# A change to a kernel

A Trainium2 kernel in Tile. Each change is traced through the code before it is run; then its result is given, and at the end why.

## The inputs

From the reference program:

~~~python
D_MODEL = 1024
BATCH = 1
SEQ = 512
DEPTH = 1
CHUNK = 64
MIX_WIDTH = D_MODEL
CONV_WIDTH = MIX_WIDTH // 2
CONV_HEADS = 8
CONV_K = 3
POOL_WIDTH = MIX_WIDTH - CONV_WIDTH
POOL_WINDOWS = (2, 4, 8, 16)
POOL_GROUPS = len(POOL_WINDOWS)
POOL_GW = POOL_WIDTH // POOL_GROUPS
IN_PROJ = 3 * CONV_WIDTH + POOL_WIDTH
N_GROUPS = 4
EXPERTS_PER_GROUP = 8
TOP_K_EXPERTS = 2
D_EXPERT = D_MODEL // 4
PLE_DIM = 256
LN_EPS = 1e-5
DEEPNORM_ALPHA = (2.0 * DEPTH) ** 0.25
DEEPNORM_BETA = (8.0 * DEPTH) ** -0.25
kernel_name = "hybrid_conv_pool_hmoe_deepnorm_block"
_drawn_inputs = setup_inputs
def setup_inputs(seed: int = 0) -> dict:
    key = jax.random.key(seed)
    ks = jax.random.split(key, 26)
    f32 = jnp.float32
    nrm = lambda k, shape, s: (jax.random.normal(k, shape, f32) * s)
    E = EXPERTS_PER_GROUP
    return {
        "x": nrm(ks[0], (BATCH, SEQ, D_MODEL), 1.0),
        "p": nrm(ks[1], (DEPTH, BATCH, SEQ, PLE_DIM), 1.0),
        "ln_in_g": 1.0 + nrm(ks[2], (D_MODEL,), 0.02),
        "ln_in_b": nrm(ks[3], (D_MODEL,), 0.02),
        "w_in": nrm(ks[4], (DEPTH, D_MODEL, IN_PROJ), D_MODEL ** -0.5),
        "conv_w": nrm(ks[5], (DEPTH, CONV_K, CONV_WIDTH), CONV_K ** -0.5),
        "conv_b": nrm(ks[6], (DEPTH, CONV_WIDTH), 0.02),
        "pool_w": nrm(ks[7], (DEPTH, POOL_GROUPS, POOL_GW, POOL_GW), POOL_GW ** -0.5),
        "pool_scale": 1.0 + nrm(ks[8], (DEPTH, POOL_WIDTH), 0.02),
        "w_out": nrm(ks[9], (DEPTH, MIX_WIDTH, D_MODEL), MIX_WIDTH ** -0.5 * DEEPNORM_BETA),
        "ln1_g": 1.0 + nrm(ks[10], (DEPTH, D_MODEL), 0.02),
        "ln1_b": nrm(ks[11], (DEPTH, D_MODEL), 0.02),
        "w_rg": nrm(ks[12], (DEPTH, D_MODEL, N_GROUPS), D_MODEL ** -0.5),
        "b_rg": nrm(ks[13], (DEPTH, N_GROUPS), 0.01),
        "w_re": nrm(ks[14], (DEPTH, N_GROUPS, D_MODEL, E), D_MODEL ** -0.5),
        "b_re": nrm(ks[15], (DEPTH, N_GROUPS, E), 0.01),
        "w_gate": nrm(ks[16], (DEPTH, N_GROUPS, E, D_MODEL, D_EXPERT), D_MODEL ** -0.5),
        "w_up": nrm(ks[17], (DEPTH, N_GROUPS, E, D_MODEL, D_EXPERT), D_MODEL ** -0.5),
        "w_down": nrm(ks[18], (DEPTH, N_GROUPS, E, D_EXPERT, D_MODEL), D_EXPERT ** -0.5 * DEEPNORM_BETA),
        "w_pg": nrm(ks[19], (DEPTH, D_MODEL, D_MODEL), D_MODEL ** -0.5),
        "b_pg": nrm(ks[20], (DEPTH, D_MODEL), 0.02),
        "w_ple": nrm(ks[21], (DEPTH, PLE_DIM, D_MODEL), PLE_DIM ** -0.5 * DEEPNORM_BETA),
        "ln2_g": 1.0 + nrm(ks[22], (DEPTH, D_MODEL), 0.02),
        "ln2_b": nrm(ks[23], (DEPTH, D_MODEL), 0.02),
    }
def setup_inputs(seed=0):
    import zlib
    import numpy as np
    out = dict(_drawn_inputs(seed))
    spreads = {}
    factors = {'conv_b': 5.587,
     'pool_scale': 6.178,
     'b_rg': 31.277,
     'b_re': 17.923,
     'b_pg': 29.514,
     'ln2_g': 8.036,
     'ln2_b': 8.24,
     'ln_in_b': 3.905}
    for name, (base, spread) in spreads.items():
        noise = np.random.default_rng([zlib.crc32(name.encode()), seed]).standard_normal(out[name].shape)
        drawn = base * np.exp(spread * noise) if base else spread * noise
        out[name] = __import__('jax').numpy.asarray(drawn.astype(out[name].dtype))
    for name, factor in factors.items():
        out[name] = (out[name] * factor).astype(out[name].dtype)
    return out
~~~

## The kernel

This version passes the check below.

~~~python
import numpy as np
from contextlib import ExitStack
import concourse.bass as bass
import concourse.tile as tile
from concourse import mybir
from concourse.bass import ds
from concourse._compat import with_exitstack
F32 = mybir.dt.float32
F32R = mybir.dt.float32r
BF16 = mybir.dt.bfloat16
F16 = mybir.dt.float16
U32 = mybir.dt.uint32
I32 = mybir.dt.int32
AF = mybir.ActivationFunctionType
OP = mybir.AluOpType
AX = mybir.AxisListType
PSUM = bass.MemoryType.PSUM
DRAM = bass.MemoryType.DRAM
P = 128
T = 512
NC = T // P
D = 1024
KD = D // P
E = 32
EPG = 8
NG = 4
F = 256
CK = 3
WINDOWS = (2, 4, 8, 16)
ALPHA = 2.0 ** 0.25
EPS = 1e-5
NST = 4
SEQ = 'qhpqhpqpppp'
_Q = [tuple((18 + 4 * i + j, 32) for j in range(4)) for i in range(3)]
_H = [((4, 96), (30, 32)), ((5, 96), (31, 32))]
_P = [((6 + 2 * i, 64), (7 + 2 * i, 64)) for i in range(6)]
ORDER_S = [((0, 64), (1, 64)), ((2, 64), (3, 64))] + [{"q": _Q, "h": _H, "p": _P}[k].pop(0) for k in SEQ]
def _layout():
    slots, cap, g0 = [], {}, {}
    def slot(*lanes):
        s = len(slots)
        q, out = 0, []
        for r, w in lanes:
            cap[r], g0[r] = w, s * P + q
            while w:
                m = 64 if (w >= 64 and q % 64 == 0) else 32
                out.append((q, m, r))
                q += m
                w -= m
        slots.append(out)
    for lanes in ORDER_S:
        slot(*lanes)
    return slots, [cap[r] for r in range(E)], [g0[r] for r in range(E)]
SLOTS, CAP, G0 = _layout()
NS = len(SLOTS)
NOV = 8
_c = {}
_n = 0
for _name, _w in (("ident", 128), ("lg", 8), ("lb", 8), ("l1g", 8), ("l1b", 8),
                  ("cw", 12), ("cb", 4), ("psc", 4), ("rcnt", 16), ("rb", 40),
                  ("keyrow", 32), ("keycol", 1), ("ecol", 1), ("g0col", 1), ("endcol", 1), ("capcol", 1),
                  ("tok1", 4), ("utri", 128), ("iota", 512)):
    _c[_name] = slice(_n, _n + _w)
    _n += _w
NPAR = _n
NPA = _c["lb"].stop
ROWS = ("ln_in_g", "ln_in_b", "ln1_g", "ln1_b", "ln2_g", "ln2_b", "b_pg")
BIG = 8192.0
def _host(I):
    f = lambda k: np.ascontiguousarray(np.asarray(I[k]))
    par = np.zeros((P, NPAR), np.float32)
    t = np.arange(P)
    par[:, _c["ident"]] = np.eye(P)
    par[:, _c["utri"]] = t[:, None] < t[None, :]
    par[:, _c["iota"]] = np.arange(512)
    par[:, _c["tok1"]] = t[:, None] + 1 + 128 * np.arange(4)
    for k, n in (("lg", "ln_in_g"), ("lb", "ln_in_b"), ("l1g", "ln1_g"), ("l1b", "ln1_b")):
        par[:, _c[k]] = f(n).reshape(8, P).T
    par[:, _c["cw"]] = f("conv_w")[0].reshape(CK, 4, P).transpose(2, 0, 1).reshape(P, 12)
    par[:, _c["cb"]] = f("conv_b")[0].reshape(4, P).T
    par[:, _c["psc"]] = f("pool_scale")[0].reshape(4, P).T
    par[:, _c["rcnt"]] = 1.0 / np.arange(1, 17)
    par[:, _c["rb"]] = np.concatenate([f("b_rg").reshape(-1), np.full(4, -3e38), f("b_re").reshape(-1)])
    key = np.array([2.0 ** 23 - 2.0 ** 16 * e if e < NST else 32 - e for e in range(E)])
    par[:, _c["keyrow"]] = key
    par[:E, _c["keycol"]] = key[:, None]
    par[:E, _c["ecol"]] = np.arange(E)[:, None]
    par[:E, _c["g0col"]] = np.array(G0)[:, None]
    par[:E, _c["capcol"]] = np.array(CAP)[:, None]
    par[:E, _c["endcol"]] = np.array(G0)[:, None] + np.array(CAP)[:, None]
    rows = np.stack([f(k).reshape(-1) for k in ROWS])
    kp = lambda a, n: a.reshape(a.shape[0] // P, P, n).transpose(1, 0, 2)
    blk = lambda a, n: np.stack([kp(a[:, j:j + n], n) for j in range(0, a.shape[1], n)])
    wr = np.concatenate([f("w_rg")[0], np.zeros((D, 4), np.float32)] + [f("w_re")[0][g] for g in range(NG)], axis=1)
    gu = np.concatenate([f("w_gate")[0].reshape(E, D, F), f("w_up")[0].reshape(E, D, F)], axis=2)
    wx = np.empty((E, 3, P, 2048), np.float32)
    wx[:, :2] = gu.reshape(E, 2, 4, P, 512).transpose(0, 1, 3, 2, 4).reshape(E, 2, P, 2048)
    wx[:, 2] = f("w_down")[0].reshape(E, 2, P, D).transpose(0, 2, 1, 3).reshape(E, P, 2048)
    win = blk(f("w_in")[0], 128)
    return {
        "x": f("x")[0],
        "par": par,
        "rows": rows,
        "pT": kp(f("p")[0, 0].T, T),
        "win": win.reshape(8, 2, P, D).transpose(0, 2, 1, 3),
        "wout": blk(f("w_out")[0], 256),
        "wpg": blk(f("w_pg")[0], 512).reshape(2, P, 2, 2048).transpose(0, 2, 1, 3),
        "wple": blk(f("w_ple")[0], 512),
        "wr": kp(wr, 40),
        "poolw": f("pool_w")[0].transpose(1, 0, 2),
        "wx": wx,
    }
@with_exitstack
def block_kernel(ctx: ExitStack, tc: tile.TileContext, I, out):
    nc = tc.nc
    V, A, G, PE, SP = nc.vector, nc.scalar, nc.gpsimd, nc.tensor, nc.sync
    const = ctx.enter_context(tc.tile_pool(name="const", bufs=1))
    p1 = ctx.enter_context(tc.tile_pool(name="p1", bufs=1))
    small = ctx.enter_context(tc.tile_pool(name="small", bufs=1))
    ps = ctx.enter_context(tc.tile_pool(name="ps", bufs=1, space=PSUM))
    dram = ctx.enter_context(tc.tile_pool(name="dram", bufs=1, space=DRAM))
    ctx.enter_context(tc.manual_schedule())
    _pi = [0]
    banks = {"u": [0, 1, 2, 3], "t": [4, 5, 6, 7]}
    def pst(tag, nm="", shape=(P, 512), dt=F32):
        _pi[0] += 1
        banks[tag].append(banks[tag].pop(0))
        return ps.tile(list(shape), dt, tag=f"b{banks[tag][-1]}", name=f"{tag}{_pi[0]}_{nm}")
    def sm(nm, *shape, dt=F32, tag=None, bufs=1):
        return small.tile([P, *shape], dt, tag=tag or nm, bufs=bufs, name=nm)
    def s32(nm, *shape, dt=F32):
        return small.tile([E, *shape], dt, tag=nm, name=nm)
    def tmp(tag, bufs, shape, nm, dt=F32):
        return p1.tile(shape, dt, tag=tag, bufs=bufs, name=nm)
    par = const.tile([P, NPAR], F32, name="par")
    C = {k: par[:, v] for k, v in _c.items()}
    idn = C["ident"]
    tok = const.tile([P, NC, D], F32, name="tok")
    wrt = const.tile([P, KD, 40], F32, name="wrt")
    ob = const.tile([P, P], BF16, name="ob")
    ub = const.tile([P, P], BF16, name="ub")
    onf = const.tile([P, P], F32, name="onf")
    eps_t = const.tile([P, 1], F32, name="eps_t")
    h1d = dram.tile([1 + T, D], F32, name="h1d")
    SLOT = {}
    def mm3(o, lh, ll, rh, rl, start, stop):
        PE.matmul(o, lh, rh, start=start, stop=False)
        PE.matmul(o, lh, rl, start=False, stop=False)
        PE.matmul(o, ll, rh, start=False, stop=stop)
    stt_, mvt, rst, nmt = {}, {}, {}, {}
    def ln_part(key, src, h, n=2):
        if h == 0:
            stt_[key] = sm(f"st{key}", n, 6, tag=f"st{n}", bufs=4)
        V.bn_stats(stt_[key][:, h, :], src[:, h * (D // n):(h + 1) * (D // n)])
    def ln_var(key):
        mvt[key] = sm(f"mv{key}", 2, tag="mv", bufs=4)
        V.bn_aggr(mvt[key], stt_[key])
        rst[key] = sm(f"rs{key}", 1, tag="rs", bufs=4)
        A.activation(rst[key], mvt[key][:, 1:2], AF.Sqrt, bias=eps_t)
    def ln_rs(key):
        V.reciprocal(rst[key], rst[key])
    def ln_nm(key):
        nmt[key] = sm(f"nm{key}", 1, tag="nm", bufs=4)
        V.tensor_scalar(nmt[key], mvt[key][:, 0:1], rst[key], -1.0, OP.mult, OP.mult)
    raws, wsp = {}, {}
    def load_raw(n, parts=1):
        raws[n] = tmp(f"raw{n % 2}", 1, [P, 2, D], f"raw_{n}")
        if n < 8:
            src = I["win"][ORDER[n]]
        else:
            src = I["wout"][n - 8].rearrange("p (j k) n -> p j (k n)", j=2)
        for j in range(parts):
            js = slice(j * 2 // parts, (j + 1) * 2 // parts)
            SP.dma_start(raws[n][:, js, :], src[:, js, :])
    def split(n, js=(0, 1), eng=None):
        if n not in wsp:
            if n < 10:
                t = [tmp(f"wsp{2 * (n % 2) + i}", 1, [P, 2, D], f"ws_{n}_{i}", F32R) for i in range(2)]
                wsp[n] = [[t[i][:, j, :] for j in range(2)] for i in range(2)]
            else:
                t = tmp(("xa", "xb")[n - 10], 1, [P, 2, D], f"ws_{n}_1", F32R)
                wsp[n] = [[tmp(f"x{2 * (n - 10) + j}", 1, [P, D], f"ws_{n}_0{j}", F32R) for j in range(2)],
                          [t[:, j, :] for j in range(2)]]
        h, l = wsp[n]
        for j in js:
            A.copy(h[j], raws[n][:, j, :])
            (eng or V).tensor_sub(l[j], raws[n][:, j, :], h[j].bitcast(F32))
    ORDER = [4, 2, 0, 6, 7, 5, 3, 1]
    SP.dma_start(tok[:, 0, :], I["x"][0:P])
    SP.dma_start(tok[:, 1, :], I["x"][P:2 * P])
    SP.dma_start(par[:, 0:NPA], I["par"][:, 0:NPA])
    raws[0] = tmp("raw0", 1, [P, 2, D], "raw_0")
    SP.dma_start(tok[:, 2, :], I["x"][2 * P:3 * P])
    SP.dma_start(raws[0][:, 0, :], I["win"][ORDER[0]][:, 0, :])
    SP.dma_start(tok[:, 3, :], I["x"][3 * P:4 * P])
    SP.dma_start(raws[0][:, 1, :], I["win"][ORDER[0]][:, 1, :])
    load_raw(1)
    SP.dma_start(par[:, NPA:], I["par"][:, NPA:])
    mx = tmp("mx", 1, [P, 2080], "mx")
    fy = [mx[:, 0:T], mx[:, T:2 * T]]
    cz, poolw = mx[:, 1024:1026 + T], mx[:, 1540:2052].rearrange("p (g n) -> p g n", g=4)
    oqm, oqb = mx[:, 1024:1536].bitcast(F16), mx[:, 1540:2052].bitcast(BF16)
    SP.dma_start(poolw, I["poolw"])
    bc = tmp("bc", 1, [P, 2, D], "bc0")
    for j in range(2):
        SP.dma_start(bc[:, j, :], I["rows"][j:j + 1].broadcast_to([P, D]))
    SP.dma_start(wrt, I["wr"])
    G.memset(eps_t, EPS)
    G.memset(ob, 1.0)
    G.memset(onf, 1.0)
    warm = sm("warm", 1)
    A.activation(warm, eps_t, AF.Sqrt)
    wps = pst("u", "warm")
    for _ in range(WARM):
        PE.matmul(wps[:, 0:P], ob, ob, start=True, stop=True)
    hTh2 = [tmp(f"x{i}", 1, [P, 2, T], f"hTh{i}", F32R) for i in range(4)]
    hTl4 = [tmp(("xa", "xb")[i], 1, [P, 4, T], f"hTl{i}", F32R) for i in range(2)]
    hTl2 = [hTl4[i // 2][:, 2 * (i % 2):2 * (i % 2) + 2, :] for i in range(4)]
    hTh, hTl = [t[:, k, :] for t in hTh2 for k in range(2)], [t[:, k, :] for t in hTl2 for k in range(2)]
    hps = {}
    def norm0(c):
        if c < 2:
            A.activation(tok[:, c, :], tok[:, c, :], AF.Identity, bias=nmt[c], scale=rst[c])
        else:
            G.tensor_scalar(tok[:, c, :], tok[:, c, :], rst[c], nmt[c], OP.mult, OP.add)
    def tr0(half):
        hps[half] = [pst("t", f"h{half}") for _ in range(4)]
        for c in range(2):
            for k in range(KD):
                PE.transpose(hps[half][k // 2][:, (k % 2) * 256 + c * P:(k % 2) * 256 + (c + 1) * P],
                             tok[:, 2 * half + c, k * P:(k + 1) * P], idn)
    fulls = {}
    def full0(half, kk):
        fulls[half, kk] = tmp(("cv", "ct")[kk % 2], 2, [P, 2, 256], f"full{half}{kk}")
        for i in range(2):
            src, dst = hps[half][kk][:, i * 256:(i + 1) * 256], fulls[half, kk][:, i, :]
            g, b = C["lg"][:, 2 * kk + i:2 * kk + i + 1], C["lb"][:, 2 * kk + i:2 * kk + i + 1]
            if i == 0:
                A.activation(dst, src, AF.Identity, bias=b, scale=g)
            else:
                V.tensor_scalar(dst, src, g, b, OP.mult, OP.add)
    def split0(half, kk):
        sl = slice(half * 256, half * 256 + 256)
        A.copy(hTh2[kk][:, :, sl], fulls[half, kk])
        (G if kk % 2 else V).tensor_sub(hTl2[kk][:, :, sl], fulls[half, kk], hTh2[kk][:, :, sl].bitcast(F32))
    ups = {}
    def umm(n, j, half, ks):
        if (n, j) not in ups:
            ups[n, j] = pst("u", f"u{n}{j}")
        o = ups[n, j]
        ns = slice(0, 512) if half is None else slice(half * 256, half * 256 + 256)
        h, l = wsp[n]
        for k in ks:
            kn = slice(k * P, (k + 1) * P)
            mm3(o[:, ns], h[j][:, kn], l[j][:, kn], hTh[k][:, ns], hTl[k][:, ns], k == 0, k == KD - 1)
    ln_part(0, tok[:, 0, :], 0)
    ln_part(0, tok[:, 0, :], 1)
    ln_var(0)
    ln_part(1, tok[:, 1, :], 0)
    ln_rs(0)
    ln_nm(0)
    norm0(0)
    ln_part(1, tok[:, 1, :], 1)
    ln_var(1)
    ln_part(2, tok[:, 2, :], 0)
    ln_rs(1)
    ln_nm(1)
    norm0(1)
    ln_part(2, tok[:, 2, :], 1)
    ln_var(2)
    ln_rs(2)
    ln_nm(2)
    norm0(2)
    tr0(0)
    split(0, (0,))
    full0(0, 0)
    full0(0, 1)
    split0(0, 0)
    ln_part(3, tok[:, 3, :], 0)
    full0(0, 2)
    split0(0, 1)
    ln_part(3, tok[:, 3, :], 1)
    ln_var(3)
    full0(0, 3)
    split0(0, 2)
    ln_rs(3)
    ln_nm(3)
    split0(0, 3)
    norm0(3)
    umm(0, 0, 0, range(KD))
    split(0, (1,))
    umm(0, 1, 0, range(KD))
    tr0(1)
    split(1, (0,))
    umm(1, 0, 0, range(KD))
    full0(1, 0)
    full0(1, 1)
    split(1, (1,), G)
    split0(1, 0)
    full0(1, 2)
    split0(1, 1)
    full0(1, 3)
    split0(1, 2)
    split0(1, 3)
    umm(1, 1, 0, range(KD))
    load_raw(2)
    load_raw(3)
    for j in range(2):
        umm(0, j, 1, range(KD))
    yTh = [tmp(f"yh{i}", 1, [P, KD, 256], f"yTh{i}", F32R) for i in range(2)]
    yTl = [tmp(f"yl{i}", 1, [P, KD, 256], f"yTl{i}", F32R) for i in range(2)]
    def put_y(k, full):
        for i in range(2):
            f = full[:, i * 256:(i + 1) * 256]
            A.copy(yTh[i][:, k, :], f)
            V.tensor_sub(yTl[i][:, k, :], f, yTh[i][:, k, :].bitcast(F32))
    pm = {}
    def pool_a(g, u):
        w = WINDOWS[g]
        v = tmp("vp", 1, [P, 16 + T], f"vp{g}")
        V.memset(v[:, 0:16], 0.0)
        A.copy(v[:, 16:], u)
        s, sh = v, 1
        while sh < w:
            s2 = tmp("sp", 2, [P, 16 + T], f"sp{g}_{sh}")
            lo_ = 2 * sh - 1
            V.tensor_add(s2[:, lo_:], s[:, lo_:], s[:, lo_ - sh:16 + T - sh])
            s, sh = s2, sh * 2
        m = tmp("ct", 2, [P, T], f"pm{g}")
        V.scalar_tensor_tensor(m, s[:, 16:], 1.0 / w, v[:, 16:], OP.mult, OP.subtract)
        hd = sm(f"hd{g}", 16, tag="hd", bufs=2)
        V.tensor_mul(hd[:, 0:w - 1], s[:, 16:16 + w - 1], C["rcnt"][:, 0:w - 1])
        V.tensor_sub(m[:, 0:w - 1], hd[:, 0:w - 1], v[:, 16:16 + w - 1])
        pm[g] = m
    def pool_b(g):
        o = pst("t", f"pw{g}")
        PE.matmul(o, poolw[:, g, :], pm[g], start=True, stop=True)
        fy.reverse()
        full = fy[0]
        V.tensor_scalar_mul(full, o, C["psc"][:, g:g + 1])
        put_y(4 + g, full)
    vbuf, zbuf = {}, {}
    def conv_epi(b, i, u):
        if b >= 4:
            v = tmp("cv", 2, [P, T], f"cv{i}")
            A.copy(v, u)
            vbuf[i] = v
        elif b >= 2:
            z = cz
            V.memset(z[:, 0:2], 0.0)
            V.tensor_mul(z[:, 2:], u, vbuf[i])
            t = tmp("ct", 2, [P, T], f"ct{i}")
            cw = lambda k: C["cw"][:, k * 4 + i:k * 4 + i + 1]
            V.tensor_scalar(t, z[:, 0:T], cw(0), C["cb"][:, i:i + 1], OP.mult, OP.add)
            for k in (1, 2):
                V.scalar_tensor_tensor(t, z[:, k:k + T], cw(k), t, OP.mult, OP.add)
            zbuf[i] = t
        else:
            fy.reverse()
            full = fy[0]
            V.tensor_mul(full, u, zbuf[i])
            put_y(i, full)
    for j in range(2):
        z = tmp("rw", 2, [1, 512], f"zero{j}")
        G.memset(z, 0.0)
        G.dma_start(h1d[0:1, j * 512:(j + 1) * 512], z)
    def residual0():
        for j in range(2):
            A.mul(bc[:, j, :], bc[:, j, :], ALPHA)
        for c in range(NC):
            G.tensor_mul(tok[:, c, :], tok[:, c, :], bc[:, 0, :])
            G.tensor_add(tok[:, c, :], tok[:, c, :], bc[:, 1, :])
        bc1 = tmp("bc", 1, [P, 2, D], "bc1")
        for j in range(2):
            SP.dma_start(bc1[:, j, :], I["rows"][2 + j:3 + j].broadcast_to([P, D]))
        return bc1
    wrg, rbb = const.tile([P, KD, 40], F32, name="wrg"), const.tile([P, 40], F32, name="rbb")
    b1r = {}
    def router_prep(kk):
        for k in range(4 * kk, 4 * kk + 4):
            G.tensor_scalar(wrg[:, k, :], wrt[:, k, :], C["l1g"][:, k:k + 1], 0.0, OP.mult, OP.add)
            b1r[k] = tmp("full", 4, [P, P], f"b1r{k}")
            G.tensor_scalar(b1r[k], onf, C["l1b"][:, k:k + 1], 0.0, OP.mult, OP.add)
    def router_bias(kk):
        if kk == 0:
            b1r["p"] = pst("t", "rb")
        for k in range(4 * kk, 4 * kk + 4):
            PE.matmul(b1r["p"][:, 0:40], b1r[k], wrt[:, k, :], start=(k == 0), stop=(k == KD - 1))
        if kk == 1:
            V.tensor_tensor(rbb, b1r["p"][:, 0:40], C["rb"], OP.add)
    ple = {}
    def ple_loads():
        ple["pT"] = [tmp(("vp", "pm")[k], 1, [P, T], f"pT{k}") for k in range(2)]
        for k in range(2):
            SP.dma_start(ple["pT"][k], I["pT"][:, k, :])
        for h in range(2):
            r = tmp("rw", 2, [1, 512], f"bpg{h}")
            SP.dma_start(r, I["rows"][6:7, h * 512:(h + 1) * 512])
            ple["b", h] = r
    def ple_loads2(h):
        ple["w", h] = [tmp("sp", 2, [P, 512], f"wple{h}{k}") for k in range(2)]
        for k in range(2):
            SP.dma_start(ple["w", h][k], I["wple"][h][:, k, :])
    pend = []
    for n in range(8):
        b = ORDER[n]
        for j in range(2):
            if n == 1:
                umm(n, j, 1, range(KD))
            elif n > 1:
                umm(n, j, None, range(KD))
            while pend and (n >= 6 or len(pend) > 1):
                pend.pop(0)()
            if j == 0 and n >= 1:
                split(n + 1, (0,))
                split(n + 1, (1,), G if n < 3 else V)
                load_raw(n + 3)
            u = ups[n, j]
            if b >= 6:
                g = 2 * (b - 6) + j
                pool_a(g, u)
                pend.append(lambda g=g: pool_b(g))
            else:
                conv_epi(b, 2 * (b % 2) + j, u)
        if n in (2, 4):
            router_prep(n // 2 - 1)
        if n == 2:
            bc1 = residual0()
        if n in (4, 6):
            router_bias(n // 2 - 2)
        if n == 5:
            ple_loads()
            ple_loads2(0)
    pieces = [("pg", 0, 0), ("pg", 0, 1)]
    for s, lanes in enumerate(SLOTS):
        rs = list(dict.fromkeys(r for _, _, r in lanes))
        for j in range(3):
            pieces += [("x", r, j) for r in rs]
        if s == PG1_AFTER:
            pieces += [("pg", 1, 0), ("pg", 1, 1)]
    free = ["ra0"]
    W = {}
    regs = {}
    clk, ready = {"pe": 0.0, "dma": -2.0}, {}
    def pump(n=99, eng=SP):
        while free and pieces and n:
            n -= 1
            kind, r, j = pieces[0]
            if kind == "x" and r >= NST and "eid" not in regs:
                return
            pieces.pop(0)
            tag = free.pop(0)
            w = tmp(tag, 1, [P, 2048], f"w_{kind}{r}_{j}")
            if kind == "pg":
                eng.dma_start(w, I["wpg"][r, j])
            elif r < NST:
                eng.dma_start(w, I["wx"][r, j])
            else:
                if r not in regs:
                    regs[r] = SP.value_load(regs["eid"][r:r + 1, 0:1], min_val=0, max_val=E - 1)
                SP.dma_start(w, I["wx"][ds(regs[r], 1), j].rearrange("o p n -> p (o n)"))
            if "eid" in regs:
                clk["dma"] = max(clk["dma"], clk["pe"] + 1.5) + 2.92
            W[kind, r, j] = (w, tag)
            ready[kind, r, j] = clk["dma"] + 2.0
    bc2, ytags = [], []
    def done(*keys):
        for k in keys:
            tag = W.pop(k)[1]
            if tag == "bc" and len(pieces) < 16:
                bc2.append(tmp("bc", 1, [P, 2, D], "bc2"))
            elif k[0] == "x" and not ytags:
                ytags.append(tag)
            else:
                free.append(tag)
        pump()
    lrow = {}
    def last_load():
        for i, tag in enumerate(("vp", "pm", "sp", "sp")):
            lrow[i] = tmp(tag, 2 if tag == "sp" else 1, [1, 512], f"row2{i}")
            SP.dma_start(lrow[i], I["rows"][4 + i // 2:5 + i // 2, (i % 2) * 512:(i % 2) * 512 + 512])
    def last_rows():
        if not bc2:
            bc2.append(tmp("bc", 1, [P, 2, D], "bc2"))
        for i in range(4):
            G.partition_broadcast(bc2[0][:, i // 2, (i % 2) * 512:(i % 2) * 512 + 512], lrow[i])
    h1T = tmp("h1T", 1, [P, KD, T], "h1T")
    korder = [0, 1, 4, 5, 6, 7, 2, 3]
    def wout(c, j, mid=None):
        o = pst("u", f"o{c}{j}")
        h, l = wsp[8 + j]
        i, cs = c // 2, slice((c % 2) * P, (c % 2 + 1) * P)
        for n, k in enumerate(korder):
            if mid and n == 2:
                mid()
            kn = slice((k % 4) * 256, (k % 4 + 1) * 256)
            mm3(o[:, 0:256], yTh[i][:, k, cs], yTl[i][:, k, cs], h[k // 4][:, kn], l[k // 4][:, kn], n == 0, n == KD - 1)
        js = slice(j * 256, (j + 1) * 256)
        def add():
            V.tensor_add(tok[:, c, js], tok[:, c, js], o[:, 0:256])
            ln_part(f"1{c}", tok[:, c, :], j, 4)
        return add
    def ln1(c):
        key = f"1{c}"
        ln_var(key)
        ln_rs(key)
        for h in range(2):
            hs = slice(h * 512, (h + 1) * 512)
            V.tensor_scalar(tok[:, c, hs], tok[:, c, hs], mvt[key][:, 0:1], rst[key], OP.subtract, OP.mult)
    xnT = {}
    def tr1(c):
        for kk in range(2):
            pt = pst("t", f"tr{c}{kk}")
            for k in range(4):
                PE.transpose(pt[:, k * P:(k + 1) * P], tok[:, c, (4 * kk + k) * P:(4 * kk + k + 1) * P], idn)
            xnT[c, kk] = fy[kk].rearrange("p (k t) -> p k t", t=P)
            (A.copy if kk == 0 else V.tensor_copy)(xnT[c, kk], pt.rearrange("p (k t) -> p k t", t=P))
    def h1t(c):
        for k in range(KD):
            A.activation(h1T[:, k, c * P:(c + 1) * P], xnT[c, k // 4][:, k % 4, :], AF.Identity,
                         bias=C["l1b"][:, k:k + 1], scale=C["l1g"][:, k:k + 1])
    def affine1(c, eng=G):
        G.tensor_mul(tok[:, c, :], tok[:, c, :], bc1[:, 0, :])
        G.tensor_add(tok[:, c, :], tok[:, c, :], bc1[:, 1, :])
        eng.dma_start(h1d[1 + c * P:1 + (c + 1) * P, :], tok[:, c, :])
    def scale1(c):
        G.tensor_scalar(tok[:, c, :], tok[:, c, :], ALPHA, 0.0, OP.mult, OP.add)
    L = sm("L", NC, 40)
    mg, me = sm("mg", NC, 8), sm("me", NC, EPG)
    A12 = sm("A12", 2, NC, E)
    Ab = sm("Ab", NC, E, dt=BF16)
    rps = {}
    def router(c):
        rps[c] = pst("t", f"lg{c}")
        for k in range(KD):
            PE.matmul(rps[c][:, 0:40], xnT[c, k // 4][:, k % 4, :], wrg[:, k, :], start=(k == 0), stop=(k == KD - 1))
    def route(c):
        V.tensor_tensor(L[:, c, :], rps[c][:, 0:40], rbb, OP.add)
        ig, ie = sm("ig", 8, dt=U32), sm("ie", EPG, dt=U32)
        og, sel, es, oe = sm("og", NG), sm("sel", NG, EPG), sm("es", EPG), sm("oe", 2, EPG)
        V.max(mg[:, c, :], L[:, c, 0:8])
        V.max_index(ig, mg[:, c, :], L[:, c, 0:8])
        V.tensor_tensor(og, C["iota"][:, 0:NG], ig[:, 0:1].broadcast_to([P, NG]), OP.is_equal)
        ogb = og.unsqueeze(2).broadcast_to([P, NG, EPG])
        V.tensor_tensor(sel, L[:, c, 8:].rearrange("p (g e) -> p g e", g=NG), ogb, OP.mult)
        V.tensor_reduce(es, sel.rearrange("p g e -> p e g"), AX.X, OP.add)
        V.max(me[:, c, :], es)
        V.max_index(ie, me[:, c, :], es)
        V.tensor_tensor(oe, C["iota"][:, 0:EPG].unsqueeze(1).broadcast_to([P, 2, EPG]),
                        ie[:, 0:2].unsqueeze(2).broadcast_to([P, 2, EPG]), OP.is_equal)
        V.tensor_tensor(A12[:, :, c, :].rearrange("p i (g e) -> p i g e", g=NG),
                        ogb.unsqueeze(1).broadcast_to([P, 2, NG, EPG]),
                        oe.unsqueeze(2).broadcast_to([P, 2, NG, EPG]), OP.mult)
        V.tensor_tensor(Ab[:, c, :], A12[:, 0, c, :], A12[:, 1, c, :], OP.add)
    quanta, hold = [], []
    def ple_unit(h, c, tag):
        cs, hs = slice(c * P, (c + 1) * P), slice(h * 512, (h + 1) * 512)
        st = {}
        def gate(k):
            if k == 0:
                st["g"], st["e"] = pst(tag, f"pg{h}{c}"), pst(tag, f"pe{h}{c}")
            PE.matmul(st["g"], h1T[:, k, cs], W["pg", h, k // 4][0][:, (k % 4) * 512:(k % 4 + 1) * 512],
                      start=(k == 0), stop=False)
            if k == KD - 1:
                PE.matmul(st["g"], onf[0:1, :], ple["b", h], start=False, stop=True)
                st["s"] = tmp("ct", 2, [P, T], f"sgp{h}{c}")
                A.activation(st["s"], st["g"], AF.Sigmoid)
        def emb(k):
            PE.matmul(st["e"], ple["pT"][k][:, cs], ple["w", h][k], start=(k == 0), stop=(k == 1))
            if k == 1:
                def add():
                    V.tensor_mul(st["s"], st["e"], st["s"])
                    G.tensor_add(tok[:, c, hs], tok[:, c, hs], st["s"])
                if hold:
                    hold.append(add)
                else:
                    add()
                if c == NC - 1:
                    done(("pg", h, 0), ("pg", h, 1))
                    if h == 0:
                        ple_loads2(1)
        quanta.extend([lambda k=k: gate(k) for k in range(KD)] + [lambda k=k: emb(k) for k in range(2)])
    def there():
        return quanta and (len(quanta) > 40 or (("pg", 1, 1) in W and ready["pg", 1, 1] < clk["pe"]))
    def fill(n):
        while n > 0 and quanta and (n > 50 or there()):
            quanta.pop(0)()
            clk["pe"] += 0.86
            n -= 1
    def fill_until(*keys):
        t, n = max(ready[k] for k in keys), 0
        while there() and clk["pe"] + 0.86 * LEAN < t and n < MAXF:
            fill(1)
            n += 1
        clk["pe"] = max(clk["pe"], t)
    adds = [wout(c, 0) for c in range(NC)]
    split(9)
    load_raw(11)
    for a in adds:
        a()
    split(10)
    split(11)
    free += ["raw0", "raw1", "wsp0", "wsp1"]
    pump()
    G.tensor_copy(ub, C["utri"])
    g0r, endr = s32("g0r", P, dt=BF16), s32("endr", P, dt=BF16)
    G.tensor_scalar(g0r, ob[0:E, :], C["g0col"][0:E, :], None, OP.mult)
    G.tensor_scalar(endr, ob[0:E, :], C["endcol"][0:E, :], None, OP.mult)
    for c in range(NC):
        wout(c, 1)()
    free += ["wsp2", "wsp3"]
    pump()
    for c in range(NC):
        wout(c, 2)()
        if c:
            tr1(c - 1)
            affine1(c - 1)
        add = wout(c, 3, (lambda: router(2)) if c == 3 else None)
        if c == 3:
            route(2)
            h1t(2)
        add()
        ln1(c)
        if c in (1, 2):
            router(c - 1)
            route(c - 1)
            h1t(c - 1)
        if c == 1:
            free += ["yh0", "yl0"]
            pump()
        if c > 1:
            scale1(c - 2)
    free += ["xa", "xb", "yh1", "yl1"]
    pump(PUMPS[0])
    hold.append(None)
    banks.update({"t": [4, 5], "q": [6, 7], "g": [0], "u": [1, 2, 3], "z": [6, 7, 3, 0, 1, 2, 4, 5]})
    for h in range(2):
        for c in range(NC):
            ple_unit(h, c, "q")
    fill(FILL[0])
    tr1(3)
    affine1(3, A)
    free.append("bc")
    pump(PUMPS[1], A)
    fill(FILL[1])
    router(3)
    fill(FILL[2])
    route(3)
    cnp = pst("t", "cnt")
    for c in range(NC):
        PE.matmul(cnp[0:E, 0:E], ob[:, 0:E], Ab[:, c, :], start=(c == 0), stop=(c == NC - 1))
    for c in range(NC):
        PE.matmul(cnp[0:E, E:E + 1], Ab[:, c, :], ob[:, 0:1], start=(c == 0), stop=(c == NC - 1))
    kr, kc, cnt = s32("kr", E), s32("kc", 1), s32("cnt", 1)
    V.scalar_tensor_tensor(kr, cnp[0:E, 0:E], 64.0, C["keyrow"][0:E, :], OP.mult, OP.add)
    V.scalar_tensor_tensor(kc, cnp[0:E, E:E + 1], 64.0, C["keycol"][0:E, :], OP.mult, OP.add)
    cmp = s32("cmp", E, dt=BF16)
    V.tensor_scalar(cmp, kr, kc, None, OP.is_lt)
    V.tensor_copy(cnt, cnp[0:E, E:E + 1])
    rkp = pst("t", "rank")
    PE.matmul(rkp[0:E, 0:E], ob[0:E, 0:E], cmp, start=True, stop=True)
    roT = s32("roT", E, dt=BF16)
    V.tensor_scalar(roT, rkp[0:E, 0:E], C["ecol"][0:E, :], None, OP.is_equal)
    et, ef = s32("et", E), s32("ef", 1)
    V.tensor_tensor(et, roT, C["iota"][0:E, 0:E], OP.mult)
    V.tensor_reduce(ef, et, AX.X, OP.add)
    fill(FILL[3])
    enp = pst("t", "ends")
    PE.matmul(enp[:, 0:E], endr, roT, start=True, stop=True)
    ends = sm("ends", E)
    V.tensor_copy(ends, enp[:, 0:E])
    pos = pst("t", "pos")
    pos3 = pos[:, 0:NC * E].rearrange("p (c e) -> p c e", e=E)
    for c in range(NC):
        for c2 in range(c + 1):
            PE.matmul(pos3[:, c, :], ob if c2 < c else ub, Ab[:, c2, :], start=(c2 == 0), stop=False)
        PE.matmul(pos3[:, c, :], g0r, roT, start=False, stop=True)
    fill(FILL[4])
    def bcE(a):
        return a.unsqueeze(1).broadcast_to([P, NC, E])
    gp = sm("gp", NC, E)
    V.tensor_tensor(gp, pos3, bcE(ends), OP.is_ge)
    V.scalar_tensor_tensor(gp, gp, BIG, pos3, OP.mult, OP.add)
    gq = sm("gq", 2 * NC, E)
    def lists(gp, iotas, ns, nm, oq):
        V.tensor_tensor(gq.rearrange("p (i c) e -> p i c e", i=2), A12,
                        gp.unsqueeze(1).broadcast_to([P, 2, NC, E]), OP.mult)
        gi, si = sm("gi", 2 * NC, 1, dt=I32), sm("si", 2 * NC, 1, dt=I32)
        with nc.allow_low_precision(reason="whole numbers"):
            V.tensor_reduce(gi, gq, AX.X, OP.add)
        V.tensor_scalar(si, gi, 7, None, OP.arith_shift_right)
        V.tensor_scalar(gi, gi, 127, None, OP.bitwise_and)
        oq = oq.rearrange("p (a q) -> p a q", q=P)
        V.tensor_tensor(oq, C["iota"][:, 0:P].unsqueeze(1).broadcast_to([P, 2 * NC, P]),
                        gi.broadcast_to([P, 2 * NC, P]), OP.is_equal)
        osl = sm("osl", 2 * NC, ns, dt=F16, tag="osl")
        V.tensor_tensor(osl, iotas.unsqueeze(1).broadcast_to([P, 2 * NC, ns]),
                        si.broadcast_to([P, 2 * NC, ns]), OP.is_equal)
        r = sm("r0", 2, NC, ns, dt=F16)
        V.tensor_tensor(r, osl.rearrange("p (i c) s -> p i c s", i=2),
                        C["tok1"].unsqueeze(1).unsqueeze(3).broadcast_to([P, 2, NC, ns]), OP.mult)
        tp = pst("t", f"tab{nm}")
        for a in range(2 * NC):
            PE.matmul(tp[:, 0:ns], oq[:, a, :], r[:, a // NC, a % NC, :], start=(a == 0), stop=(a == 2 * NC - 1))
        idx, tkf = sm("idx" + nm, ns, dt=I32), sm("tkf" + nm, ns)
        V.tensor_copy(idx, tp[:, 0:ns])
        V.tensor_scalar(tkf, tp[:, 0:ns], -1.0, None, OP.add)
        return oq, osl, idx, tkf
    def slot_weights(oq, osl, ns, nm, ob_):
        tp = pst("t", f"wt{nm}")
        ob_ = ob_.rearrange("p (a q) -> p a q", q=P)
        V.tensor_copy(ob_, oq)
        for j in range(3):
            r3 = sm(f"r3{j}", 2 * NC, ns, dt=BF16, tag=f"r{(j + 1) % 3}")
            V.tensor_tensor(r3, osl, wparts[j].rearrange("p i c -> p (i c)").unsqueeze(2).broadcast_to(
                [P, 2 * NC, ns]), OP.mult)
            for a in range(2 * NC):
                PE.matmul(tp[:, 0:ns], ob_[:, a, :], r3[:, a, :], start=(j == 0 and a == 0),
                          stop=(j == 2 and a == 2 * NC - 1))
        wsl = sm("wsl" + nm, ns)
        V.tensor_copy(wsl, tp[:, 0:ns])
        return wsl
    xgs, xTs, gps, ohs, acts, aTs, ys = {}, {}, {}, {}, {}, {}, {}
    def gather(s, idx, i, dst=None):
        xgs[s] = tmp(f"x{s % 2}", 1, [P, D], f"xg{s}") if dst is None else dst
        clk["dma"] += 1.46
        G.indirect_dma_start(out=xgs[s], out_offset=None, in_=h1d,
                             in_offset=bass.IndirectOffsetOnAxis(ap=idx[:, i:i + 1], axis=0),
                             bounds_check=T, oob_is_err=False)
    def xtr(s, dst=None):
        xTs[s] = tmp(f"x{2 + s % 2}", 1, [P, KD, P], f"xT{s}") if dst is None else dst
        for kk in range(2):
            pt = pst("t", f"xt{s}{kk}")
            for k in range(4):
                PE.transpose(pt[:, k * P:(k + 1) * P], xgs[s][:, (4 * kk + k) * P:(4 * kk + k + 1) * P], idn)
            A.copy(xTs[s][:, 4 * kk:4 * kk + 4, :], pt.rearrange("p (k t) -> p k t", t=P))
    def gate_up(s, lanes, kh):
        if kh == 0:
            gps[s] = pst("g" if s < NS else "q", f"gu{s}")
        g = gps[s]
        for k in range(4 * kh, 4 * kh + 4):
            for q, m, r in lanes:
                PE.matmul(g[q:q + m, :], xTs[s][:, k, q:q + m],
                          W["x", r, kh][0][:, (k % 4) * 512:(k % 4 + 1) * 512],
                          start=(k == 0), stop=(k == KD - 1), tile_position=(0, q))
        clk["pe"] += 3.45
        done(*[("x", r, kh) for r in dict.fromkeys(r for _, _, r in lanes)])
    def act(s, wsl, tkf, i, oh=None):
        g = gps[s]
        sa = tmp("ct", 2, [P, 2, F], f"sa{s}")
        A.activation(sa[:, 0, :], g[:, 0:F], AF.Sigmoid)
        V.tensor_mul(sa[:, 0, :], g[:, 0:F], sa[:, 0, :])
        V.scalar_tensor_tensor(sa[:, 1, :], g[:, F:2 * F], wsl[:, i:i + 1], sa[:, 0, :], OP.mult, OP.mult)
        acts[s] = sa
        ohs[s] = tmp("cv", 2, [P, T], f"oh{s}", F32R) if oh is None else oh
        V.tensor_scalar(ohs[s], C["iota"], tkf[:, i:i + 1], None, OP.is_equal)
    def atr(s):
        pt = pst("t", f"at{s}")
        for c in range(2):
            PE.transpose(pt[:, c * P:(c + 1) * P], acts[s][:, 1, c * P:(c + 1) * P], idn)
        aTs[s] = tmp("full", 4, [P, 2, P], f"aT{s}")
        A.copy(aTs[s], pt[:, 0:2 * P].rearrange("p (c t) -> p c t", t=P))
    def down(s, lanes, y2=None):
        if y2 is None:
            y2 = tmp(ytags[0], 1, [P, 2, D], f"y{s}", F32R)
        yh, yl = y2[:, 0, :], y2[:, 1, :]
        for h in range(2):
            y = pst("t" if s == NS - 1 else "u", f"y{s}{h}")
            hs = slice(h * 512, (h + 1) * 512)
            for c in range(2):
                for q, m, r in lanes:
                    PE.matmul(y[q:q + m, :], aTs[s][:, c, q:q + m],
                              W["x", r, 2][0][:, c * D + h * 512:c * D + (h + 1) * 512],
                              start=(c == 0), stop=(c == 1), tile_position=(0, q))
            if s == NS - 1 and h == 1:
                last_add(ZO[0], 0)
                residual(ZO[2])
            A.copy(yh[:, hs], y)
            V.tensor_sub(yl[:, hs], y, yh[:, hs].bitcast(F32))
            ys[s] = (yh, yl)
        clk["pe"] += 3.6
        done(*[("x", r, 2) for r in dict.fromkeys(r for _, _, r in lanes)])
    def scatter(s, cs=range(NC)):
        yh, yl = ys[s]
        for c in cs:
            for h in range(2):
                hs = slice(h * 512, (h + 1) * 512)
                o = pst("u", f"sc{s}{c}{h}")
                PE.matmul(o, ohs[s][:, c * P:(c + 1) * P], yh[:, hs], start=True, stop=False)
                PE.matmul(o, ohs[s][:, c * P:(c + 1) * P], yl[:, hs], start=False, stop=True)
                V.tensor_add(tok[:, c, hs], tok[:, c, hs], o)
            clk["pe"] += 0.88
    oq, osl, idx, tkf = lists(gp, C["iota"][:, 0:NS], NS, "m", oqm)
    gather(0, idx, 0)
    gather(1, idx, 1)
    eid = s32("eid", 1, dt=I32)
    G.tensor_copy(eid, ef)
    A.copy(warm[0:E, :], ef)
    pump(99, A)
    regs["eid"] = eid
    pump()
    scale1(2)
    scale1(3)
    gx, wt, dd, dn = sm("gx", NC, NG), sm("wt", 2, NC), sm("dd", NC, 1), sm("dn", NC, 1)
    gsum = sm("gsum", NC, 1)
    V.tensor_tensor(gx, L[:, :, 0:NG], mg[:, :, 0:1].broadcast_to([P, NC, NG]), OP.subtract)
    V.tensor_tensor(dd, me[:, :, 1:2], me[:, :, 0:1], OP.subtract)
    A.activation(gx, gx, AF.Exp)
    A.activation(dd, dd, AF.Exp)
    V.tensor_reduce(gsum, gx, AX.X, OP.add)
    V.reciprocal(gsum, gsum)
    V.tensor_scalar(dn, dd, 1.0, None, OP.add)
    V.reciprocal(dn, dn)
    V.tensor_tensor(dn, dn, gsum, OP.mult)
    V.tensor_copy(wt[:, 0, :].unsqueeze(2), dn)
    V.tensor_tensor(wt[:, 1, :].unsqueeze(2), dd, dn, OP.mult)
    wparts = [sm(f"wp{j}", 2, NC, dt=BF16) for j in range(3)]
    for j in range(3):
        V.tensor_copy(wparts[j], wt)
        if j < 2:
            V.tensor_tensor(wt, wt, wparts[j], OP.subtract)
    for add in hold[1:]:
        add()
    hold.clear()
    fill(FILL[5])
    xtr(0)
    gate_up(0, SLOTS[0], 0)
    wsl = slot_weights(oq, osl, NS, "m", oqb)
    gate_up(0, SLOTS[0], 1)
    h1t(3)
    free.append("mx")
    pump()
    ov, ui, u = s32("ov", 1), s32("ui", 1, dt=I32), s32("u", 1, dt=BF16)
    nov_t = small.tile([1, 1], I32, tag="nov", name="nov")
    def units():
        capp, capb = pst("t", "cap"), s32("capb", 1, dt=BF16)
        V.tensor_copy(capb, C["capcol"][0:E, :])
        PE.matmul(capp[0:E, 0:1], roT, capb, start=True, stop=True)
        V.tensor_tensor(ov, cnt, capp[0:E, 0:1], OP.subtract)
        V.tensor_scalar(ui, ov, 0.0, 31.0, OP.max, OP.add)
        V.tensor_scalar(ui, ui, 5, None, OP.arith_shift_right)
        V.tensor_copy(u, ui)
    def units_sum():
        nvp = pst("t", "nov")
        PE.matmul(nvp[0:1, 0:1], u, ob[0:E, 0:1], start=True, stop=True)
        V.tensor_copy(nov_t, nvp[0:1, 0:1])
    def overflow():
        nov = nc.values_load(nov_t[0:1, 0:1], min_val=0, max_val=E)
        with tc.If(nov > 0):
            ocp, orp, eop = pst("t", "offc"), pst("t", "offr"), pst("u", "eov")
            scr, xgT = [tmp(free.pop(0), 1, [P, 2048], nm) for nm in ("scr", "xgT")]
            oho = tmp("rw", 2, [P, T], "oho", F32R)
            y2o = tmp(free.pop(0), 1, [P, 2, D], "y2o", F32R)
            fa, fb = scr[:, 0:512], scr[0:E, 512:640].bitcast(BF16)
            base, go = fa[:, 0:E], fa[:, P:P + NC * E].rearrange("p (c e) -> p c e", e=E)
            ur, om, om2 = fb[:, 0:P], fb[:, P:P + E], fb[:, P + E:P + 2 * E]
            off, offe, ec = s32("off", 1), s32("offe", 1), s32("ec", 1, dt=BF16)
            PE.matmul(ocp[0:E, 0:1], ub[0:E, 0:E], u, start=True, stop=True)
            V.tensor_copy(off, ocp[0:E, 0:1])
            V.tensor_tensor(offe, off, u, OP.add)
            V.tensor_scalar(om, C["iota"][0:E, 0:E], off, None, OP.is_ge)
            V.tensor_scalar(om2, C["iota"][0:E, 0:E], offe, None, OP.is_lt)
            V.tensor_tensor(om, om, om2, OP.mult)
            V.tensor_copy(ec, C["ecol"][0:E, :])
            PE.matmul(eop[0:E, 0:1], om, ec, start=True, stop=True)
            eov = s32("eov", 1, dt=I32)
            V.tensor_copy(eov, eop[0:E, 0:1])
            V.tensor_copy(ur, u.broadcast_to([E, P]))
            PE.matmul(orp[:, 0:E], ur, ub[0:E, 0:E], start=True, stop=True)
            V.scalar_tensor_tensor(base, orp[:, 0:E], 32.0, ends, OP.mult, OP.subtract)
            V.tensor_scalar(go, gp, BIG, 2.0 * BIG, OP.is_lt, OP.mult)
            V.tensor_tensor(go, go, gp, OP.add)
            V.tensor_tensor(go, go, bcE(base), OP.add)
            V.tensor_scalar(go, go, -BIG, None, OP.add)
            oqo, oslo, idxo, tkfo = lists(go, C["iota"][:, 0:NOV], NOV, "o", scr[:, 1024:1536].bitcast(F16))
            wslo = slot_weights(oqo, oslo, NOV, "o", scr[:, 1536:2048].bitcast(BF16))
            def quad(j):
                s = NS + j
                lanes = [(32 * l, 32, ("v", j, l)) for l in range(4)]
                ev = [SP.value_load(eov[4 * j + l:4 * j + l + 1, 0:1], min_val=0, max_val=E - 1) for l in range(4)]
                def load(i):
                    for l in range(4):
                        tag = free.pop(0)
                        w = tmp(tag, 1, [P, 2048], f"w_v{j}{l}_{i}")
                        SP.dma_start(w, I["wx"][ds(ev[l], 1), i].rearrange("o p n -> p (o n)"))
                        W["x", ("v", j, l), i] = (w, tag)
                gather(s, idxo, j, xgT[:, 0:D])
                xtr(s, xgT[:, D:].rearrange("p (k t) -> p k t", t=P))
                for kh in range(2):
                    load(kh)
                    gate_up(s, lanes, kh)
                act(s, wslo, tkfo, j, oho)
                atr(s)
                load(2)
                down(s, lanes, y2o)
                scatter(s)
                if j + 1 < NOV:
                    with tc.If(nov > 4 * (j + 1)):
                        quad(j + 1)
            quad(0)
    zs = {}
    def residual(c):
        for h in range(2):
            zs[c, h] = pst("z", f"z{c}{h}")
            PE.matmul(zs[c, h], idn, tok[:, c, h * 512:(h + 1) * 512], start=True, stop=False)
    def add_rows(s, c, h):
        hs = slice(h * 512, (h + 1) * 512)
        for i in range(2):
            PE.matmul(zs[c, h], ohs[s][:, c * P:(c + 1) * P], ys[s][i][:, hs], start=False, stop=(s == NS - 1 and i == 1))
    def last_add(c, h):
        key = f"2{c}"
        add_rows(NS - 1, c, h)
        if h == 0:
            stt_[key] = sm(f"st{key}", 2, 6, tag="st2", bufs=4)
        V.bn_stats(stt_[key][:, h, :], zs[c, h])
    clk["pe"] = 8.0
    for s in range(NS):
        lanes = SLOTS[s]
        rs = list(dict.fromkeys(r for _, _, r in lanes))
        end = s == NS - 1
        if end:
            fill(99)
            last_load()
            last_rows()
            overflow()
            banks.update({"z": [6, 7, 3, 1, 2, 0], "u": [2, 0]})
            residual(ZO[0])
        if s:
            fill_until(*[("x", r, 0) for r in rs])
            gate_up(s, lanes, 0)
            if not end:
                scatter(s - 1, (0, 1))
            else:
                for h in range(2):
                    add_rows(s - 1, ZO[0], h)
                residual(ZO[1])
            fill_until(*[("x", r, 1) for r in rs])
            gate_up(s, lanes, 1)
        act(s, wsl, tkf, s)
        if s + 2 < NS:
            gather(s + 2, idx, s + 2)
        if end:
            for h in range(2):
                add_rows(s - 1, ZO[1], h)
            scatter(s - 1, ZO[2:3])
            atr(s)
            scatter(s - 1, ZO[3:4])
            banks["z"] = [2, 0] + banks["t"]
        else:
            xtr(s + 1)
            if s:
                scatter(s - 1, (2,))
            else:
                fill(FILL0)
            atr(s)
            clk["pe"] += 1.2
            if s:
                scatter(s - 1, (3,))
        if s == 1:
            units()
        if s == 2:
            units_sum()
        fill(FILLS[s])
        fill_until(*[("x", r, 2) for r in rs])
        down(s, lanes)
    bc2 = bc2[0]
    def last_norm(c):
        key = f"2{c}"
        ln_rs(key)
        ln_nm(key)
        for h in range(2):
            hs = slice(h * 512, (h + 1) * 512)
            A.activation(tok[:, c, hs], zs[c, h], AF.Identity, bias=nmt[key], scale=rst[key])
    def last_affine(c, eng, lo, hi):
        hs = slice(lo, hi)
        eng.tensor_mul(tok[:, c, hs], tok[:, c, hs], bc2[:, 0, hs])
        eng.tensor_add(tok[:, c, hs], tok[:, c, hs], bc2[:, 1, hs])
    def store(c):
        SP.dma_start(out[c * P:(c + 1) * P], tok[:, c, :])
    last_add(ZO[0], 1)
    ln_var(f"2{ZO[0]}")
    for i in (1, 2, 3):
        last_add(ZO[i], 0)
        last_norm(ZO[i - 1])
        last_add(ZO[i], 1)
        if i == 1:
            residual(ZO[3])
        ln_var(f"2{ZO[i]}")
    last_norm(ZO[3])
    for c, eng, lo, hi in AFF:
        last_affine(c, V if eng == "V" else G, lo, hi)
        if hi == D:
            store(c)
PG1_AFTER = 2
WARM = 56
PUMPS = (4, 2)
FILL = (3, 1, 3, 0, 4, 4)
FILL0 = 2
FILLS = [2] * 13
LEAN = 1.0
MAXF = 5
AFF = [(2, "G", 0, 1024), (0, "G", 0, 768), (3, "V", 0, 1024), (0, "V", 768, 1024), (1, "V", 0, 1024)]
ZO = (2, 0, 3, 1)
def kernel(**inputs):
    import concourse.bacc as _bacc
    from concourse.bass_utils import run_bass_kernel_spmd as _run
    nc = _bacc.Bacc("TRN2", target_bir_lowering=False, num_devices=1)
    arrays = {k + "_in": np.ascontiguousarray(v) for k, v in _host(inputs).items()}
    I = {k[:-3]: nc.dram_tensor(k, v.shape, mybir.dt.from_np(v.dtype), kind="ExternalInput").ap()
         for k, v in arrays.items()}
    out = nc.dram_tensor("out_dram", (T, D), F32, kind="ExternalOutput").ap()
    with tile.TileContext(nc) as tc:
        block_kernel(tc, I, out)
    r = _run(nc, [arrays], core_ids=[0])
    return r.results[0]["out_dram"].reshape(1, T, D)
~~~

## The check

Each version is built for the chip and then run in the instruction-level simulator with its race detector on. The run must end, and the outputs must be finite and agree with the reference within bounds. A version can fail by a data race, a semaphore race, a deadlock, NaN or inf, wrong values, a read of memory that it has not written, or a refusal by the build. The simulator fills memory that was never written with NaN and refuses most reads of bytes that still belong to an earlier tile. Tile gives a tile its slot at its first write; tiles of one tag take their slots in the order in which the code first writes them, while other ready work may be reordered; a deadlock over slots is found when the kernel is built. The race detector takes semaphore waits and drains, with what follows from them, as order. Queue order serves between TensorE's matmuls and transposes, except in the row-tile case below; on another engine it does not order a compute instruction's write after an earlier compute instruction's read, whatever the distance. It also counts as data races, when nothing orders them, two engines on one PSUM bank and 32-partition quadrant, reads included; two matmuls from different row tiles of one tiling mode into one bank and quadrant; and two Pool instructions in which different Q7 cores both read or both write the same 16 partitions, the cores being counted from each operand's start partition. A wait on an engine's compute instruction covers its earlier compute instructions. Most reads of SBUF or PSUM bytes last written under another tensor's name are refused, padding included.

## Change 1, to the kernel above

~~~diff
--- before.py
+++ after.py
@@ -762,7 +762,7 @@
         A.copy(aTs[s], pt[:, 0:2 * P].rearrange("p (c t) -> p c t", t=P))
     def down(s, lanes, y2=None):
         if y2 is None:
-            y2 = tmp(ytags[0], 1, [P, 2, D], f"y{s}", F32R)
+            y2 = tmp(ytags[0] if s < NS - 1 else free.pop(0), 1, [P, 2, D], f"y{s}", F32R)
         yh, yl = y2[:, 0, :], y2[:, 1, :]
         for h in range(2):
             y = pst("t" if s == NS - 1 else "u", f"y{s}{h}")
@@ -773,8 +773,11 @@
                               W["x", r, 2][0][:, c * D + h * 512:c * D + (h + 1) * 512],
                               start=(c == 0), stop=(c == 1), tile_position=(0, q))
             if s == NS - 1 and h == 1:
+                residual(ZO[2])
                 last_add(ZO[0], 0)
-                residual(ZO[2])
+                banks["z"] = list(banks["t"])
+                residual(ZO[3], (0,))
+                add_rows(s - 1, ZO[3], (0,))
             A.copy(yh[:, hs], y)
             V.tensor_sub(yl[:, hs], y, yh[:, hs].bitcast(F32))
             ys[s] = (yh, yl)
@@ -898,18 +901,27 @@
                     with tc.If(nov > 4 * (j + 1)):
                         quad(j + 1)
             quad(0)
-    zs = {}
-    def residual(c):
-        for h in range(2):
+    zs, tsp = {}, {}
+    def split_tok(c, eng):
+        hs, ls = tsp["h"][:, c, :], tsp["l", c // 2][:, c % 2, :]
+        A.copy(hs, tok[:, c, :])
+        eng.tensor_sub(ls, tok[:, c, :], hs.bitcast(F32))
+        tsp[c] = (hs, ls)
+    def zadd(c, h, lhs, rows, last=False):
+        first = (c, h) not in zs
+        if first:
             zs[c, h] = pst("z", f"z{c}{h}")
-            PE.matmul(zs[c, h], idn, tok[:, c, h * 512:(h + 1) * 512], start=True, stop=False)
-    def add_rows(s, c, h):
-        hs = slice(h * 512, (h + 1) * 512)
         for i in range(2):
-            PE.matmul(zs[c, h], ohs[s][:, c * P:(c + 1) * P], ys[s][i][:, hs], start=False, stop=(s == NS - 1 and i == 1))
+            PE.matmul(zs[c, h], lhs, rows[i][:, h * 512:(h + 1) * 512], start=first and i == 0, stop=last and i == 1)
+    def residual(c, hs=(0, 1)):
+        for h in hs:
+            zadd(c, h, tsp["id"], tsp[c])
+    def add_rows(s, c, hs=(0, 1)):
+        for h in hs:
+            zadd(c, h, ohs[s][:, c * P:(c + 1) * P], ys[s], s == NS - 1)
     def last_add(c, h):
         key = f"2{c}"
-        add_rows(NS - 1, c, h)
+        add_rows(NS - 1, c, (h,))
         if h == 0:
             stt_[key] = sm(f"st{key}", 2, 6, tag="st2", bufs=4)
         V.bn_stats(stt_[key][:, h, :], zs[c, h])
@@ -921,31 +933,34 @@
         if end:
             fill(99)
             last_load()
+            overflow()
+            banks["z"] = [6, 7, 3, 1, 2, 0]
+            tsp["id"] = tmp("x3", 1, [P, P], "idr", F32R)
+            A.copy(tsp["id"], idn)
+            tsp["h"] = tmp("h1T", 1, [P, NC, D], "tokh", F32R)
+            for i in range(2):
+                tsp["l", i] = tmp(free.pop(0), 1, [P, 2, D], f"tokl{i}", F32R)
+            for i, eng in enumerate((V, G, G, V)):
+                split_tok(ZO[i], eng)
             last_rows()
-            overflow()
-            banks.update({"z": [6, 7, 3, 1, 2, 0], "u": [2, 0]})
-            residual(ZO[0])
         if s:
             fill_until(*[("x", r, 0) for r in rs])
             gate_up(s, lanes, 0)
             if not end:
                 scatter(s - 1, (0, 1))
             else:
-                for h in range(2):
-                    add_rows(s - 1, ZO[0], h)
-                residual(ZO[1])
+                residual(ZO[0])
+                add_rows(s - 1, ZO[0])
+                add_rows(s - 1, ZO[1])
             fill_until(*[("x", r, 1) for r in rs])
             gate_up(s, lanes, 1)
         act(s, wsl, tkf, s)
         if s + 2 < NS:
             gather(s + 2, idx, s + 2)
         if end:
-            for h in range(2):
-                add_rows(s - 1, ZO[1], h)
-            scatter(s - 1, ZO[2:3])
+            residual(ZO[1])
+            add_rows(s - 1, ZO[2])
             atr(s)
-            scatter(s - 1, ZO[3:4])
-            banks["z"] = [2, 0] + banks["t"]
         else:
             xtr(s + 1)
             if s:
@@ -984,7 +999,8 @@
         last_norm(ZO[i - 1])
         last_add(ZO[i], 1)
         if i == 1:
-            residual(ZO[3])
+            residual(ZO[3], (1,))
+            add_rows(NS - 2, ZO[3], (1,))
         ln_var(f"2{ZO[i]}")
     last_norm(ZO[3])
     for c, eng, lo, hi in AFF:
~~~

### Trace

1. Hunks in order.
- `down`: for slot 12 the y tile takes `free.pop(0)` instead of `ytags[0]`.
- `down` at h == 1: `residual(ZO[2])` moves ahead of `last_add(ZO[0], 0)`. `banks["z"]` becomes a copy of `banks["t"]`, and half 0 of ZO[3] gets its residual and slot-11 rows.
- `zs, tsp`, `split_tok`, `zadd`: the residual becomes F32R identity times high and low halves of `tok`. `start` is set by the first toucher of `(c, h)`.
- End block: `overflow()` comes before `last_rows()`. New tiles are `idr` (tag x3), `tokh` (tag h1T) and `tokl0/1` (popped tags). The z list stays [6,7,3,1,2,0], and "u" is no longer set.
- Last slot: the `scatter(s - 1, ...)` calls give way to `add_rows` into PSUM.
- Tail: half 1 of ZO[3] gets its residual and slot-11 rows when i == 1.

2. Is every contribution added exactly once? ORDER_S has 2 + 11 entries, so NS = 13 and the last slot is 12. Slot 10 goes to `tok` by scatter at s = 11: (0,1), (2,), (3,). Slot 11 goes to PSUM: ZO[0] = 2 and ZO[1] = 0 after the first gate half, ZO[2] = 3 after `act`, ZO[3] = 1 half 0 in `down` and half 1 in the tail. Slot 12 comes by `last_add` for all eight halves. Residuals come for 2, for 0 after `act`, for 3 in `down`, and for 1 in two halves. The tally is complete, with nothing doubled.

3. Does `split_tok` read `tok` too early or too late? `fill(99)` has run the embedding adds, scatter(10) was issued at s = 11, and `overflow()` adds to `tok` before the split. `tok` is next written in `last_norm`, after the splits. Its value is final when split.

4. Start flags. For ZO[1], `add_rows(11)` comes first, so `first and i == 0` gives start=True over 128 partitions and 512 columns. The residual then finds `(0, h)` in `zs` and accumulates. `first` is taken before the pst call, and only i = 0 starts. Stop falls on slot 12, i = 1, the last write for each half. Each half owns one 2 KiB bank, so no start clears another group's bits; the Trainium skill's PSUM page says start clears the whole bank over the quadrants written.

5. Bank trip. z pops 6, 7 for ZO[0], then 3, 1 for ZO[1], then 2, 0 for ZO[2]. Bank 0 holds `gps[12]`. Its readers are the sigmoid and two Vector instructions in `act`, which is issued before `add_rows(s - 1, ZO[2])`; Tile waits for that release. Banks 6 and 7 last served "q" (ple and overflow gates); 1, 2 and 3 served "u" (slot 11's y and the scatters), all read earlier in the code. After the overflow nothing calls `pst("u")`, since `down` of slot 12 uses "t", so dropping the "u" update cannot collide.

6. The t copy. With t = [A, B]: `atr(12)` takes A, y12 half 0 takes B, y12 half 1 takes A, leaving [B, A]. The copied z gives B first, whose tile was read by `A.copy` and `V.tensor_sub` in the h = 0 trip. A is taken only at i == 1, after both readers of y12 half 1. Had the order been reversed, Tensor would wait on a copy that is issued later; the rotation closes that.

7. Queue cycle in `down`, h == 1? Tensor runs the y1 matmuls, residual(3), then add_rows(12, 2, half 0), which needs y12 half 0 from the copies of h = 0. It then runs residual(1, half 0), needing release of B. Vector runs `bn_stats`, then the sub for half 1. No instruction waits on a later one. `ys[s]` is assigned in the h = 0 trip, so `add_rows(12, ...)` finds it, and it reads columns 0:512 only.

8. Why does slot 12 need another y tag? `ys[11]` is now read to the tail, and `ytags[0]` has one buffer; reusing it would block. Two tags hold the two tiles. `ohs[11]` and `ohs[12]` sit in "cv" with 2 buffers, and nothing writes a third.

9. Does the free list last? Tags entered: ra0, raw0, raw1, wsp0 to wsp3, yh0, yl0, xa, xb, yh1, yl1, bc, mx = 15. One becomes `ytags`, bc goes to `bc2`, and six hold slot 12's weights: 7 are left. Overflow pops scr, xgT and y2o, leaving 4. Each quad load pops 4 and `done` returns 4. Two pops for tokl leave 2; `gate_up(12)` returns 4 before `down` pops one. No pop meets an empty list. In overflow `down` gets `y2o`, so its pop is not reached.

10. Sizes: tokl and y12 are 2·1024·4 = 8192 bytes, as are those tags. tokh is 4·1024·4 = 16384 and h1T is 8·512·4 = 16384. idr is 512 bytes in x3's 4096. No growth.

11. Does idr trample a live xT? `xTs` uses `x{2 + s % 2}`: slot 11 is x3, last read by `gate_up(11)`; slot 12 is x2, still live. h1T's last readers are the ple gates, drained by `fill(99)`; overflow never reads it. Both old tiles are finished.

12. Tags reused after an If: tokl may take a tag last used inside a quad. The `ct` tag already crosses that If, sa inside it and sa12 after, so Tile's ordinary release covers the kind of reuse.

13. Operand legality. `A.copy` to F32R and a subtract with `hs.bitcast(F32)` match `split` and `split0`, the latter on G too. G touches SBUF only. Both matmul operands are F32R, both start at partition 0. Two Pool subs cover the same 128 partitions from partition 0, so the core mapping matches. `last_rows` after the splits reads `lrow` tiles loaded before the If, and `bc2` is first read in `last_affine`.

14. Precision: an identity product of high plus low keeps `tok` to far below the layernorm's tolerance, the scheme already used for y. Values hold.

15. Weighing: no fault was met. The riskiest new access is the ZO[3] half-0 tile on the bank of y12 half 0, closed by the [B, A] rotation and the h = 0 reads; next is the free-list count, closed at 2 left over. The forecast is that the version passes.

Verdict before the run: it passes the check (chance of passing: 88 in 100).

### Result

The version passed the check.

## Why change 1 passed

A near version deadlocked:

~~~text
DeadlockException: Deadlock detected!
Tile y12_5244 (needed by I-5250, InstTensorCopy from kernel.py::781) is waiting for a slot of tag 'raw1' of pool 'p1' (bufs=1); all of that tag's slots are held by y11_3667.
If the tiles on a line above must be live at the same time, raise bufs= for their tag or give some of them another tag.
  line 1028, in kernel: with tile.TileContext(nc) as tc:
~~~

From that version to this one:

~~~diff
--- before.py
+++ after.py
@@ -763,5 +763,5 @@
     def down(s, lanes, y2=None):
         if y2 is None:
-            y2 = tmp(ytags[0], 1, [P, 2, D], f"y{s}", F32R)
+            y2 = tmp(ytags[0] if s < NS - 1 else free.pop(0), 1, [P, 2, D], f"y{s}", F32R)
         yh, yl = y2[:, 0, :], y2[:, 1, :]
         for h in range(2):
~~~

`add_rows` now keeps slot 11's rows in use longer. `down` for slot 12 runs while `ys[11]` still has Tensor readers to come: `add_rows(s - 1, ZO[3], (0,))` at h == 1 and `add_rows(NS - 2, ZO[3], (1,))` in the tail. The old kernel issued every read of slot 11's rows (`add_rows` into PSUM for ZO[0] and ZO[1], `scatter` into `tok` for ZO[2] and ZO[3]) before `down` of slot 12, so a single buffer of `ytags[0]` served both.

The line that keeps it right is `ytags[0] if s < NS - 1 else free.pop(0)`. Without it, y12 asks for the tag that y11 holds. The message says so: y12_5244, first written by an InstTensorCopy, waits for `raw1` (bufs=1), held by y11_3667. That fits `A.copy(yh[:, hs], y)` waiting on readers of y11 that stand later in the code, some of them behind `last_add`, which itself needs y12. The cycle beyond the slot wait is read from the code; the message names only the slot.

The rule comes from the message: tiles live together need separate slots. The popped tag exists: 15 freed, less `ytags`, `bc2` and six weights leaves 7; overflow takes three, `tokl` two, and `gate_up` of slot 12 returns four before the pop.

On a chip. No chip run of this version is shown, and a pass in the simulator leaves that open.

The trace in hindsight. The forecast was right. Step 8 decided it: `ys[11]` is read to the tail, the tag has one buffer, and reuse would block, which is what the near version's message shows. Step 9 supplied the count that makes the pop possible. Recounted: 13 slots, 15 tags, 7 left, then 4, then 2; the z order 6, 7, 3, 1, 2, 0 and the [B, A] rotation all hold. The pass settles the doubts of steps 6, 7, 11 and 12 for the simulator only. Step 15 ranked the B bank above the y12 tag, though the tag is where the near version broke.

To carry over. When a change defers the last reads of a single-buffered tile past the next tile of its tag, check that the next tile takes another slot, and count that the free list still holds a tag there.
